# A change to a kernel

A Trainium2 kernel in Tile for eight cores. Each change is traced through the code before it is run; then its result is given, and at the end why.

## The inputs

From the reference program:

~~~python
D_MODEL = 1024
BATCH = 1
SEQ = 512
DEPTH = 2
CHUNK = 64
D_MIX = D_MODEL
GDN_HEADS = 4
GDN_HEAD_DIM = 128
GDN_WIDTH = GDN_HEADS * GDN_HEAD_DIM
GDN_CONV = 4
CONV_WIDTH = D_MIX - GDN_WIDTH
CONV_KERNEL = 31
D_FF = 2816
NORM_EPS = 1e-6
Q0 = 0
K0 = Q0 + GDN_WIDTH
V0 = K0 + GDN_WIDTH
Z0 = V0 + GDN_WIDTH
A0 = Z0 + GDN_WIDTH
B0 = A0 + GDN_HEADS
G0 = B0 + GDN_HEADS
IN_COLS = G0 + 2 * CONV_WIDTH
kernel_name = "hybrid_gdn_conformer_conv_macaron"
_drawn_inputs = setup_float32
def setup_float32(seed: int = 0) -> dict:
    key = jax.random.key(0)
    ks = jax.random.split(key, 24)
    L, D = DEPTH, D_MODEL
    nrm = lambda k, s, fan: jax.random.normal(k, s, jnp.float32) * (fan ** -0.5)
    gain = lambda k, s: 1.0 + 0.05 * jax.random.normal(k, s, jnp.float32)
    dt = jnp.exp(jax.random.uniform(ks[9], (L, GDN_HEADS), jnp.float32, math.log(1e-3), math.log(1e-1)))
    return {
        "x": jax.random.normal(ks[0], (BATCH, SEQ, D), jnp.float32),
        "ffn1_norm_pre": gain(ks[1], (L, D)),
        "ffn1_w_in": nrm(ks[2], (L, D, 2 * D_FF), D),
        "ffn1_w_out": nrm(ks[3], (L, D_FF, D), D_FF),
        "ffn1_norm_post": gain(ks[4], (L, D)),
        "mix_norm_pre": gain(ks[5], (L, D)),
        "mix_w_in": nrm(ks[6], (L, D, IN_COLS), D),
        "gdn_conv_w": nrm(ks[7], (L, GDN_CONV, 3 * GDN_WIDTH), GDN_CONV),
        "gdn_a_log": jnp.log(jax.random.uniform(ks[8], (L, GDN_HEADS), jnp.float32, 1.0, 16.0)),
        "gdn_dt_bias": dt + jnp.log(-jnp.expm1(-dt)),
        "gdn_out_norm": gain(ks[10], (L, GDN_HEAD_DIM)),
        "cm_dw_w": nrm(ks[11], (L, CONV_KERNEL, CONV_WIDTH), CONV_KERNEL),
        "cm_dw_b": 0.02 * jax.random.normal(ks[12], (L, CONV_WIDTH), jnp.float32),
        "cm_ln_g": gain(ks[13], (L, CONV_WIDTH)),
        "cm_ln_b": 0.02 * jax.random.normal(ks[14], (L, CONV_WIDTH), jnp.float32),
        "mix_w_out": nrm(ks[15], (L, D_MIX, D), D_MIX),
        "mix_norm_post": gain(ks[16], (L, D)),
        "ffn2_norm_pre": gain(ks[17], (L, D)),
        "ffn2_w_in": nrm(ks[18], (L, D, 2 * D_FF), D),
        "ffn2_w_out": nrm(ks[19], (L, D_FF, D), D_FF),
        "ffn2_norm_post": gain(ks[20], (L, D)),
        "block_norm": gain(ks[21], (L, D)),
    }
def setup_float32(seed=0):
    import zlib
    import numpy as np
    out = dict(_drawn_inputs(seed))
    spreads = {}
    factors = {'cm_ln_b': 3.093}
    for name, (base, spread) in spreads.items():
        noise = np.random.default_rng([zlib.crc32(name.encode()), seed]).standard_normal(out[name].shape)
        drawn = base * np.exp(spread * noise) if base else spread * noise
        out[name] = __import__('jax').numpy.asarray(drawn.astype(out[name].dtype))
    for name, factor in factors.items():
        out[name] = (out[name] * factor).astype(out[name].dtype)
    return out
def setup_inputs():
    return {k: jnp.asarray(v).astype(jnp.bfloat16) for k, v in setup_float32(0).items()}
~~~

## The kernel

This version passes the check below. Parts that the changes do not touch are left out, as marked.

~~~python
import ml_dtypes
import numpy as np
import concourse.bass as bass
import concourse.tile as tile
from concourse import mybir
F32 = mybir.dt.float32
BF = mybir.dt.bfloat16
ALU = mybir.AluOpType
ACTF = mybir.ActivationFunctionType
ALL8 = ("core_a", "core_b", "hbm")
GROUPS = [list(range(8))]
L = 2
D = 1024
FF = 2816
FC = FF // 8
FBLK = [(0, 128), (128, 128), (256, 96)]
EPS = 1e-6
G0 = 2056
def input_shard_spec():
    return {
        "ffn1_w_out": (None, ALL8, None),
        "ffn2_w_out": (None, ALL8, None),
        "cm_dw_w": (None, None, ALL8),
        "cm_dw_b": (None, ALL8),
        "cm_ln_g": (None, ALL8),
        "cm_ln_b": (None, ALL8),
    }
def _consts():
    i = np.arange(128)
    same = (i[:, None] // 64) == (i[None, :] // 64)
    up_strict = (same & (i[:, None] < i[None, :])).astype(np.float32)
    up_incl = (same & (i[:, None] <= i[None, :])).astype(np.float32)
    lo_strict = (same & (i[:, None] > i[None, :])).astype(np.float32)
    f = np.concatenate([up_incl, lo_strict, (up_strict - 1) * 30000, (up_incl - 1) * 30000, (1 - lo_strict) * 30000], axis=1)
    ident = np.eye(128, dtype=np.float32)
    i2 = np.concatenate([np.eye(64), np.eye(64)], axis=0)
    two = np.stack([i < 64, i >= 64], axis=1)
    b = np.concatenate([ident, i2, two], axis=1).astype(ml_dtypes.bfloat16)
    return f.astype(np.float32), b
class Recorder:
    FILL = 0.5
    HOP = {"DVE": 130, "ACT": 155, "PE": 190, "POOL": 110, "SP": 0}
    def __init__(self):
        self.ops = []
        self.touch = {}
        self.bonus = 0.0
    def region(self, ap):
# ... lines 48 to 61 left out
        return p0, p0 + dims[0][1], m
    def add(self, eng, fn, reads, writes, dur, extra=0.0, after=(), dma=0.0):
        i = len(self.ops)
        deps = {}
        for a in after:
            deps[a] = "full"
        acc = [(w, True) for w in writes] + [(r, False) for r in reads]
        regs = []
        for ap, wr in acc:
            key = ap.tensor.name
            p0, p1, m = self.region(ap)
            psum = "PSUM" in str(ap.space).upper() or "PS" == str(ap.space).split(".")[-1]
            lst = self.touch.setdefault(key, [])
            for (j, q0, q1, mm, w2) in lst:
                if not (wr or w2):
                    continue
                both_pe = psum and eng == "PE" and self.ops[j]["eng"] == "PE"
                if both_pe:
                    deps.setdefault(j, "order")
                elif q0 < p1 and p0 < q1 and (m & mm).any():
                    deps[j] = "full"
            regs.append((key, p0, p1, m, wr))
        for key, p0, p1, m, wr in regs:
            lst = self.touch[key]
            if wr:
                lst[:] = [t for t in lst if not (p0 <= t[1] and t[2] <= p1 and not (t[3] & ~m).any())]
            lst.append((i, p0, p1, m, wr))
        deps.pop(i, None)
        self.ops.append(dict(eng=eng, fn=fn, dur=dur, lat=dur + extra + self.HOP[eng], deps=deps, dma=dma,
                             bonus=self.bonus))
        return i
    def schedule(self):
        ops = self.ops
# ... lines 95 to 156 left out
        ops, fill = self.ops, {}
# ... lines 158 to 179 left out
class Engine:
    def __init__(self, rec, name, real):
        self.rec, self.name, self.real = rec, name, real
    def cost(self, method, outs, ins):
        def free(ap):
            r = 1
            for _, n in list(ap.ap)[1:]:
                r *= n
            return r
        n = max([free(a) for a in outs + ins[:1]])
        f32 = any(a.dtype == F32 for a in outs + ins[:2])
        if self.name == "PE":
            n = free(outs[0])
            return n * 0.46 * (4 if ins and ins[0].dtype == F32 else 1) + 2
        if self.name == "ACT":
            return n * 0.83 + 90
        if self.name == "DVE":
            return n * (1.04 if f32 else 0.52) + 66
        return n * (2.2 if f32 else 1.6) + 130
    def __getattr__(self, method):
        real = getattr(self.real, method)
        def f(*args, **kw):
            def is_ap(x):
                return hasattr(x, "tensor") and hasattr(x, "ap")
            outs, ins = [], []
            if "out" in kw:
                outs.append(kw["out"])
            elif args:
                outs.append(args[0])
            ins = [a for a in args[1:] if is_ap(a)]
            for k, v in kw.items():
                if is_ap(v) and k != "out":
                    (outs if k == "accum_out" else ins).append(v)
            if method == "matmul" and not kw.get("start", True):
                ins.append(outs[0])
            if method == "matmul":
                ins.sort(key=lambda a: 0 if a is kw.get("lhsT") else 1)
            i = self.rec.add(self.name, lambda: real(*args, **kw), ins, outs, self.cost(method, outs, ins))
            self.rec.ops[i]["info"] = method + " " + "/".join(a.tensor.name for a in outs) + " < " + "/".join(a.tensor.name for a in ins)
            self.rec.ops[i]["banks"] = sorted({a.tensor.name for a in outs + ins if "PSUM" in str(a.space).upper()})
            self.rec.ops[i]["opens"] = method == "transpose" or bool(kw.get("start"))
            return i
        return f
def kernel(tc, ins, outs):
    nc = tc.nc
    out = outs[0]
    rec = Recorder()
    V, S, T = Engine(rec, "DVE", nc.vector), Engine(rec, "ACT", nc.scalar), Engine(rec, "PE", nc.tensor)
    G = Engine(rec, "POOL", nc.gpsimd)
    f_tab, b_tab = _consts()
    cf_dram = nc.inline_tensor(f_tab, name="cf_tab")
    cb_dram = nc.inline_tensor(b_tab, name="cb_tab")
    sel_dram = nc.inline_tensor(np.diag([1.0, -1.0]).astype(np.float32), name="sel_tab")
    half_dram = nc.inline_tensor(np.repeat(np.eye(2), 128, axis=0).astype(np.float32), name="half_tab")
    mean_tab = np.zeros((16, 128), np.float32)
    mean_tab[0::2, 0:64] = mean_tab[1::2, 64:128] = 1.0 / 512
    mean_dram = nc.inline_tensor(mean_tab, name="mean_tab")
    nc.scalar.preload_act_table_set("natural_log_exp_and_others")
    pid = nc.sync.partition_id()
# ... lines 239 to 242 left out
    with (
        tc.sbuf_pool(name="const", bufs=1) as cp,
        tc.sbuf_pool(name="wts", bufs=1) as wp,
        tc.sbuf_pool(name="xch", bufs=1) as xp,
        tc.sbuf_pool(name="work", bufs=1) as kp,
        tc.psum_pool(name="ps", bufs=1) as pp,
    ):
        banks = [pp.tile([128, 512], F32, name=f"bank{i}") for i in range(8)]
        def bank(s, i, dt=F32):
            b = banks[4 * s + i][:]
            return b if dt == F32 else b.bitcast(dt)
        by_name = {b[:].tensor.name: b for b in banks}
        def dummy(name):
            nc.tensor.matmul(by_name[name][:, 0:128], lhsT=ident, rhs=ident, start=True, stop=True, skip_group_check=True)
        rec.dummy = dummy
        rings = {}
        def kt(shape, dt, name, bufs=2):
            if name not in rings:
                rings[name] = [0, [kp.tile(shape, dt, name=f"{name}_{i}") for i in range(bufs)]]
            r = rings[name]
            r[0] += 1
            return r[1][r[0] % bufs]
        paced = []
        def load(out, in_, eng="SP", after=(), rate=330.0, extra=1600, pace=False):
            if after:
                first = out[(slice(0, 1),) + tuple(slice(0, 1) for _ in out.shape[1:])]
                rec.add("POOL", lambda: nc.gpsimd.memset(first, 0.0), [], [first], 60, after=after)
            q = {"SP": nc.sync, "ACT": nc.scalar, "POOL": nc.gpsimd}[eng]
            nbytes = 2 * int(np.prod([n for _, n in out.ap]))
            prev = paced[-2] if pace and len(paced) > 1 else None
            box = []
            def go():
                box.append(q.dma_start(out=out, in_=in_).ins)
                if prev is not None:
                    tc.add_manual_dep(box[0], prev[1][0].name, mybir.DependencyInfo(
                        mybir.DependencyClass.Sync, mybir.DependencyReason.DATA), reason="pace")
            i = rec.add(eng, go, [], [out], 380 if eng == "SP" else 60, extra=extra,
                        after=tuple(after) + ((prev[0],) if prev else ()), dma=nbytes / rate)
            if pace:
                paced.append((i, box))
            return i
        rec.bonus = 50000.0
        xrow = []
        for s in range(2):
            t = cp.tile([32, D], BF, name=f"xrow{s}")
            load(t[:], ins["x"][0, bass.ds(pid * 32 + s * 256, 32), :])
            xrow.append(t)
        cb = cp.tile([128, 194], BF, name="cb")
        load(cb[:], cb_dram[:, :], eng="ACT")
        ident, i2, two = cb[:, 0:128], cb[:, 128:192], cb[:, 192:194]
        gains = ["ffn1_norm_pre", "ffn1_norm_post", "mix_norm_pre", "mix_norm_post",
                 "ffn2_norm_pre", "ffn2_norm_post", "block_norm"]
        prow0 = cp.tile([16, 128], BF, name="prow0")
        prow = cp.tile([96, 128], BF, name="prow")
        for i, nme in enumerate(gains):
            load(prow[i * 16 - 16:i * 16, :] if i else prow0[:], ins[nme][:, :].rearrange("l (b c) -> (l b) c", c=128),
                 eng="SP" if i else "ACT")
        W = {}
        wins = {w: (wp.tile([128, 8, 2 * FC], BF, name=f"win{w}"), wp.tile([128, 3, D], BF, name=f"wout{w}")) for w in (1, 2)}
        wmix = wp.tile([128, 8, 706], BF, name="wmix")
        wmo = wp.tile([128, 2, D], BF, name="wmo")
        wmg = wp.tile([128, 2, D], BF, name="wmg")
        def gate_once(after):
            left = [after]
            return lambda: left.pop() if left else ()
        def load_ffn(l, w, after=(), pace=True):
# ... lines 309 to 314 left out
            def go(h):
                return load(win[:, h * 4:h * 4 + 4, 0:FC], src[:, h * 4:h * 4 + 4, bass.ds(pid * FC, FC)], after=gate(), pace=pace)
            def up(h):
                return load(win[:, h * 4:h * 4 + 4, FC:2 * FC], src[:, h * 4:h * 4 + 4, bass.ds(pid * FC + FF, FC)], after=gate(), pace=pace)
            def wo():
                load(wout[:, 0:2, :], wsrc[0:256, :].rearrange("(b p) c -> p b c", p=128), after=gate(), pace=pace)
                return load(wout[0:96, 2, :], wsrc[256:352, :], after=gate(), pace=pace)
            return [lambda: go(0), lambda: go(1), lambda: up(0), lambda: up(1), wo]
        def load_mix(l, after=()):
# ... lines 324 to 327 left out
            def cols(dst, off, n):
                return lambda: load(wm[:, :, dst:dst + n], src[:, :, bass.ds(off, n)], after=gate(), pace=pace)
            def wout():
                load(wo[:, 0, :], ins["mix_w_out"][l, bass.ds(head * 128, 128), :], pace=pace)
                for p in (0, 64):
                    load(wo[p:p + 64, 1, :], ins["mix_w_out"][l, bass.ds(pid * 64 + 512, 64), :], pace=pace)
# ... lines 334 to 340 left out
        rec.bonus = 0.0
        tm = cp.tile([128, 2], F32, name="tm")
        load(tm[:], half_dram[bass.ds(half * 128, 128), :], extra=5000)
        cf = cp.tile([128, 640], F32, name="cf")
        load(cf[:], cf_dram[:, :])
        triu, trils, caps, floors = cf[:, 0:128], cf[:, 128:256], cf[:, 256:512], cf[:, 512:640]
        crow = cp.tile([24, 128], BF, name="crow")
        for l in range(L):
            for i in range(3):
                load(crow[l * 12 + i * 4:l * 12 + i * 4 + 4, :],
                     ins["gdn_conv_w"][l, :, bass.ds(head * 128 + i * 512, 128)], extra=5000)
        mrow = cp.tile([40, 128], BF, name="mrow")
        V.memset(mrow[:], 0.0)
        for l in range(L):
            load(mrow[l * 16:l * 16 + 16, 0:64], ins["cm_dw_w"][l, 0:31:2, :], extra=5000)
            load(mrow[l * 16:l * 16 + 15, 64:128], ins["cm_dw_w"][l, 1:31:2, :], extra=5000)
        load(mrow[32:34, :], ins["gdn_out_norm"][:, :], extra=5000)
        for i, nme in enumerate(("cm_dw_b", "cm_ln_g", "cm_ln_b")):
            for p in (0, 64):
                load(mrow[34 + 2 * i:36 + 2 * i, p:p + 64], ins[nme][:, :], extra=5000)
        arow = cp.tile([1, 4], BF, name="arow")
        for l in range(L):
            load(arow[:, l:l + 1], ins["gdn_a_log"][l:l + 1, bass.ds(head, 1)], extra=5000)
            load(arow[:, 2 + l:3 + l], ins["gdn_dt_bias"][l:l + 1, bass.ds(head, 1)], extra=5000)
        sel = cp.tile([2, 2], F32, name="sel")
        load(sel[:], sel_dram[:, :], extra=5000)
        mean16 = cp.tile([16, 128], F32, name="mean16")
        load(mean16[:], mean_dram[:, :], extra=5000)
        ones_d = cp.tile([128, 128], BF, name="ones_d")
        V.memset(ones_d[:], 1.0 / 1024)
        zero_id = cp.tile([128, 2, 128], BF, name="zero_id")
        V.memset(zero_id[:, 0], 0.0)
        V.tensor_copy(zero_id[:, 1], ident)
        ones_h = cp.tile([128, 128], BF, name="ones_h")
        V.memset(ones_h[:], 1.0 / 128)
        ones1 = cp.tile([128, 128], BF, name="ones1")
        V.memset(ones1[:], 1.0)
        epsc = cp.tile([128, 1], F32, name="epsc")
        V.memset(epsc[:], EPS)
        onec = cp.tile([128, 1], F32, name="onec")
        V.memset(onec[:], 1.0)
        gn = cp.tile([128, 7, 2, 8], F32, name="gn")
        pt = bank(0, 3, BF)
        T.transpose(pt[:, 0:16], prow0[:], ident[0:16, 0:16])
        V.tensor_copy(gn[:, 0].rearrange("p l b -> p (l b)"), pt[:, 0:16])
        pt = bank(1, 3, BF)
        T.transpose(pt[:, 0:96], prow[:], ident[0:96, 0:96])
        V.tensor_copy(gn[:, 1:7].rearrange("p a l b -> p (a l b)"), pt[:, 0:96])
        for i in (1, 5):
            V.tensor_scalar(gn[:, i], gn[:, i], 0.5, None, ALU.mult)
        cw = cp.tile([128, 24], F32, name="cw")
        mw = cp.tile([128, 40], F32, name="mw")
        diag = cp.tile([128, 24, 128], BF, name="diag")
        cdiag = cp.tile([128, 32, 64], BF, name="cdiag")
        hp = cp.tile([128, 4], F32, name="hp")
        def mixer_consts():
            pt = bank(1, 2, BF)
            T.transpose(pt[:, 0:24], crow[:], ident[0:24, 0:24])
            T.transpose(pt[:, 64:104], mrow[:], ident[0:40, 0:40])
            V.tensor_copy(cw[:], pt[:, 0:24])
            V.tensor_copy(mw[:], pt[:, 64:104])
            pa = bank(1, 1)
            T.matmul(pa[:, 0:4], lhsT=ones1[0:1, :], rhs=arow[:], start=True, stop=True)
            S.activation(hp[:, 0:2], pa[:, 0:2], ACTF.Exp)
            V.tensor_scalar(hp[:, 0:2], hp[:, 0:2], -1.0, None, ALU.mult)
            V.tensor_copy(hp[:, 2:4], pa[:, 2:4])
        def mixer_diags(l):
            for i in range(3):
                d = slice(l * 12 + i * 4, l * 12 + i * 4 + 4)
                G.tensor_tensor(diag[:, d], ident[:, None, :].to_broadcast([128, 4, 128]),
                                cw[:, d, None].to_broadcast([128, 4, 128]), ALU.mult)
            for i in range(2):
                d = slice(l * 16 + i * 8, l * 16 + i * 8 + 8)
                G.tensor_tensor(cdiag[:, d], i2[:, None, :].to_broadcast([128, 8, 64]),
                                mw[:, d, None].to_broadcast([128, 8, 64]), ALU.mult)
        agx = xp.tile([128, 2, 8, 8, 32], BF, name="agx")
        ag = [agx[:, s] for s in range(2)]
        a2a = [xp.tile([128, 8, 256], BF, name=f"a2a{s}")[:] for s in range(2)]
        stat = xp.tile([16, 512], F32, name="stat")
        sx = xp.tile([128, 8, 128], BF, name="sx")
        yall = [xp.tile([128, 2, D], BF, name=f"yall{s}")[:] for s in range(2)]
        shared = [agx[:]] + a2a + [stat[:], sx[:]] + yall
        with tc.collective(replica_groups=GROUPS, shared_outs=shared, sems=30) as cc:
            slots = iter(cc.sems)
            def bcast(dst, src, **pat):
                sem = next(slots)
                inc = []
                big = src.shape[0] > 2
                send = rec.add("POOL", lambda: inc.append(cc.remote_dma_broadcast_einops(dst, src, remote_sem=sem, **pat)),
                               [src], [], 120, extra=700, dma=1456 / (1 if src.free_size() >= 256 else 2) if big else 50)
                return rec.add("POOL", lambda: cc.wait_inc(sem, inc[0], acquire=[dst]), [], [dst], 60, extra=60,
                               after=[send])
            def sig(dst, src, lo=0, hi=128):
                tmp = dst
                S.activation(tmp, src, ACTF.Exp, scale=-1.0)
                S.activation(tmp, tmp, ACTF.Ln, bias=onec[lo:hi])
                S.activation(dst, tmp, ACTF.Exp, scale=-1.0)
            def rms(src, dst_of, tag, bk):
                sq = kt([128, 8, 32], BF, name=f"sq{tag}", bufs=1)
                S.activation(sq[:], src, ACTF.Square)
                ps = bank(tag, bk)
                for b in range(8):
                    T.matmul(ps[:, 0:32], lhsT=ones_d[:], rhs=sq[:, b, :], start=(b == 0), stop=(b == 7))
                r = kt([128, 32], F32, name=f"rstd{tag}", bufs=1)
                S.activation(r[:], ps[:, 0:32], ACTF.Ln, bias=epsc[:])
                S.activation(r[:], r[:], ACTF.Exp, scale=-0.5)
                dst_of(r[:, None, :].to_broadcast([128, 8, 32]))
            def pre_norm(s, i, x, g):
                xg = kt([128, 8, 32], F32, name=f"xg{s}", bufs=1)
                xn = kt([128, 8, 32], BF, name=f"xn{s}", bufs=1)
                V.tensor_tensor(xg[:], x[:], g, ALU.mult)
                def fin(r):
                    V.tensor_tensor(xn[:], xg[:], r, ALU.mult)
                    last_op.append(bcast(ag[s].rearrange("p r b t -> p r (b t)"), xn[:].rearrange("p b t -> p (b t)"),
                          repeat="R p f -> S p R f"))
                last_op = []
                rms(x[:], fin, s, 3)
                return last_op[0]
# ... lines 459 to 466 left out
                def fin(r):
                    V.tensor_tensor(hg[:], hg[:], r, ALU.mult)
                    V.tensor_tensor(xo[:], x[:], hg[:], ALU.add)
# ... lines 470 to 477 left out
            def gain(name, l):
                return gn[:, gains.index(name), l, :, None].to_broadcast([128, 8, 32])
            def out_bank(a2s, q, o):
                dst = a2s[:, :, 2 * q:2 * q + 2, :].rearrange("p s d t -> p d s t")
                src = o.rearrange("p (d s t) -> p d s t", d=2, s=8)
                if q % 2 == 0:
                    S.copy(dst, src)
                else:
                    V.tensor_copy(dst, src)
            def scatter(s, i, a2s):
                bcast(a2a[s], a2s[:].rearrange("p s d t -> p s (d t)"), rearrange="R p S f -> S p R f")
            def ffn(s, l, w, i):
# ... lines 490 to 508 left out
                oo = [bank(s, q) for q in (3, 0, 1, 2)]
                for fb, (f0, m) in enumerate(FBLK):
                    for q in range(4):
                        for j in range(2):
                            b = 2 * q + j
                            T.matmul(oo[q][:, j * 256:j * 256 + 256], lhsT=wout[0:m, fb, b * 128:b * 128 + 128],
                                     rhs=hts[fb][0:m, :], start=(fb == 0 and j == 0), stop=(fb == 2), skip_group_check=True)
                        if fb == 2:
                            out_bank(a2s, q, oo[q])
                scatter(s, i, a2s)
            hq = cp.tile([128, 3, 3 + 256], BF, name="hq")
            glub = cp.tile([128, 30 + 514], BF, name="glub")
            V.memset(glub[:], 0.0)
            lb = cp.tile([128, 2, 2], F32, name="lb")
            V.memset(lb[:], float(np.log(128.0)))
            hi, lo = slice(64, 128), slice(0, 64)
            def mix(l):
                wm, wo = W["mix", l]
                def pb(i, dt=F32):
                    return bank(0, i, dt)
                def tl(shape, dt, name, bufs=1):
                    return kt(shape, dt, f"{name}_m", bufs)
                def block(dst, c0, m, s=None):
                    for b in range(8):
                        rhs = agx[:, s, :, b, :] if s is not None else agx[:, bass.ds(pe_half, 1), :, b, :]
                        T.matmul(dst, lhsT=wm[:, b, c0:c0 + m], rhs=rhs, start=(b == 0), stop=(b == 7))
                p0, p1, p2, p3 = pb(0), pb(1), pb(2), pb(3)
                for i in range(3):
                    dst = (p0[:, 0:256], p0[:, 256:512], p1[:, 0:256])[i]
                    block(dst, i * 128, 128)
                    (V.tensor_copy if i == 1 else S.copy)(hq[:, i, 3:259], dst)
                    for b in range(8):
                        T.matmul(p2[:, i * 4:i * 4 + 3], lhsT=wm[:, b, i * 128:i * 128 + 128], rhs=agx[:, 0, 7, b, 29:32],
                                 start=(b == 0), stop=(b == 7))
                tail = V.tensor_scalar(hq[:, :, 0:3], p2[:, 0:12].rearrange("p (i t) -> p i t", i=3)[:, :, 0:3], tm[:, 1:2], None, ALU.mult)
                for i in range(2):
                    j = V.tensor_scalar(wmg[:, i], wo[:, 0], tm[:, i:i + 1], None, ALU.mult)
                    rec.ops[j]["deps"][tail] = "full"
                gcl = tl([128, 256], F32, "gcl")
                block(p3[:, 0:256], 512, 128, 0)
                V.tensor_scalar(gcl[lo], p3[hi, 0:256], -40.0, None, ALU.max)
                block(p3[:, 256:512], 576, 128, 1)
                V.tensor_scalar(gcl[hi], p3[lo, 256:512], -40.0, None, ALU.max)
                block(p2[0:2, 256:512], 704, 2)
                abr = tl([2, 256], F32, "abr")
                V.tensor_copy(abr[:], p2[0:2, 256:512])
                block(p1[:, 256:512], 384, 128)
                zc = tl([128, 256], F32, "zc")
                V.tensor_scalar(zc[:], p1[:, 256:512], -40.0, None, ALU.max)
                vc = tl([128, 2, 384], F32, "vc")
                sl = tl([128, 2, 384], F32, "sl")
                qk = tl([128, 2, 256], F32, "qk")
                for u in range(2):
# ... lines 562 to 572 left out
                x = tl([128, 2, 2], F32, "gx")
                V.tensor_scalar(x[:, :, 0], pab[:, 0:4:2], hp[:, 2 + l:3 + l], None, ALU.add)
                V.tensor_copy(x[:, :, 1], pab[:, 1:4:2])
                mn = tl([128, 2, 2], F32, "gmn")
                V.scalar_tensor_tensor(mn[:], x[:], -1.0, x[:], ALU.mult, ALU.min)
                S.activation(mn[:], mn[:], ACTF.Exp)
                S.activation(mn[:], mn[:], ACTF.Ln, bias=onec[:])
                sp = tl([128, 2, 2], F32, "gsp")
                V.scalar_tensor_tensor(sp[:], x[:], 0.0, mn[:], ALU.max, ALU.add)
                V.tensor_copy(lb[:, :, 1], sp[:, :, 1])
                g = tl([128, 2], F32, "gg")
                V.tensor_scalar(g[:], sp[:, :, 0], hp[:, l:l + 1], None, ALU.mult)
                gb = tl([128, 2, 128], F32, "gb")
                V.tensor_copy(gb[:], g[:, :, None].to_broadcast([128, 2, 128]))
                pg = pb(6)
                T.matmul(pg[:, 256:258], lhsT=triu, rhs=g[:], start=True, stop=True)
# ... lines 589 to 598 left out
                for u in range(2):
                    gr = pg[:, u * 128:u * 128 + 128]
                    V.scalar_tensor_tensor(du[:, u], gr[:, None, :].to_broadcast([128, 2, 128]), gcol[:, u:u + 1],
                                           caps.rearrange("p (a c) -> p a c", a=2), ALU.subtract, ALU.min)
                    V.scalar_tensor_tensor(dl[:, u], gr, gcol[:, u:u + 1], floors, ALU.subtract, ALU.max)
                S.activation(du[:], du[:], ACTF.Exp)
                S.activation(dl[:], dl[:], ACTF.Exp, scale=-1.0)
                S.activation(egr[:], pg[:, 0:256], ACTF.Exp)
                gs = tl([128, 256], F32, "gs")
                sig(gs[:], gcl[:])
                pc = pb(7)
                for s, h in enumerate((lo, hi)):
                    t0 = s * 256
                    V.tensor_tensor(glub[lo, 30 + t0:30 + t0 + 256], p3[h, t0:t0 + 256], gs[h], ALU.mult)
                    G.tensor_copy(glub[hi, 29 + t0:29 + t0 + 256], glub[lo, 30 + t0:30 + t0 + 256])
                    for j in range(16):
                        T.matmul(pc[h, 0:256], lhsT=cdiag[:, l * 16 + j, :], rhs=glub[:, t0 + 2 * j:t0 + 2 * j + 256],
                                 start=(j == 0), stop=(j == 15))
                uu = tl([128, 2, 256], BF, "uu")
                S.activation(uu[:, 0], pc[:, 0:256], ACTF.Identity, bias=mw[:, 34 + l:35 + l])
                S.activation(uu[:, 1], pc[:, 0:256], ACTF.Square, bias=mw[:, 34 + l:35 + l])
                pst = pb(3)
                T.matmul(pst[0:2, :], lhsT=two, rhs=uu[:].rearrange("p a t -> p (a t)"), start=True, stop=True)
                sst = tl([2, 512], F32, "sst")
                S.copy(sst[:], pst[0:2, :])
                bcast(stat[:], sst[:], repeat="R p f -> S (R p) f")
                sg = tl([128, 256], F32, "sg")
                sig(sg[:], zc[:])
                zs = tl([128, 256], F32, "zs")
                V.scalar_tensor_tensor(zs[:], zc[:], mw[:, 32 + l:33 + l], sg[:], ALU.mult, ALU.mult)
                pm = pb(3)
                T.matmul(pm[:, :], lhsT=mean16[:], rhs=stat[:], start=True, stop=True)
                mu = tl([128, 512], F32, "mu")
                S.copy(mu[:, 0:256], pm[:, 0:256])
                S.activation(mu[:, 256:512], pm[:, 0:256], ACTF.Square)
                var = tl([128, 256], F32, "var")
                y = tl([128, 256], F32, "y")
                V.tensor_tensor(y[:], uu[:, 0], mu[:, 0:256], ALU.subtract)
                V.tensor_tensor(var[:], pm[:, 256:512], mu[:, 256:512], ALU.subtract)
                V.tensor_scalar(var[:], var[:], 0.0, EPS, ALU.max, ALU.add)
                S.activation(var[:], var[:], ACTF.Ln)
                S.activation(var[:], var[:], ACTF.Exp, scale=-0.5)
                V.tensor_tensor(y[:], y[:], var[:], ALU.mult)
                V.tensor_scalar(y[:], y[:], mw[:, 36 + l:37 + l], mw[:, 38 + l:39 + l], ALU.mult, ALU.add)
                V.tensor_scalar(y[:], y[:], -40.0, None, ALU.max)
                sg2 = tl([128, 256], F32, "sg2")
                sig(sg2[:], y[:])
                catc = tl([128, 256], BF, "catc")
                V.tensor_tensor(catc[:], y[:], sg2[:], ALU.mult)
                ss = tl([128, 2, 2], F32, "ss")
                jk = tl([128, 2, 256], BF, "jk")
                for i in range(2):
                    for u in range(2):
                        c = slice(i * 128, i * 128 + 128)
                        if i == 0:
                            S.activation(jk[:, u, c], qk[:, u, c], ACTF.Square, accum_out=ss[:, u, i:i + 1])
                        else:
                            V.scalar_tensor_tensor(jk[:, u, c], qk[:, u, c], 1.0, qk[:, u, c], ALU.mult, ALU.mult,
                                                   accum_out=ss[:, u, i:i + 1])
                S.activation(ss[:], ss[:], ACTF.Ln, bias=epsc[:])
                V.tensor_tensor(ss[:], ss[:], lb[:], ALU.add)
                S.activation(ss[:], ss[:], ACTF.Exp, scale=-0.5)
                kq = tl([128, 2, 2, 128], BF, "kq")
                ptr = pb(0, BF)
                t4 = tl([128, 2, 2, 128], BF, "t4")
                pA = pb(1)
                for u in range(2):
                    V.tensor_scalar(kq[:, u, 0], qk[:, u, 128:256], ss[:, u, 1:2], None, ALU.mult)
                    S.activation(kq[:, u, 1], qk[:, u, 0:128], ACTF.Copy, scale=ss[:, u, 0:1])
                    for i in range(2):
                        T.transpose(ptr[:, (u * 2 + i) * 128:(u * 2 + i) * 128 + 128], kq[:, u, i], ident)
                    src = ptr[:, u * 256:u * 256 + 256].rearrange("p (a c) -> p a c", a=2)
                    if u == 0:
                        S.copy(t4[:, u], src)
# ... lines 673 to 677 left out
                TT = tl([128, 2, 128], BF, "TT", 2)
                for u in range(2):
                    V.tensor_tensor(Xs[:, u, 0], pAv[:, u, 0], du[:, u, 0], ALU.mult)
                    V.tensor_tensor(Xs[:, u, 1], pAv[:, u, 0], dl[:, u], ALU.mult)
                G.tensor_tensor(TT[:], ident[:, None, :].to_broadcast([128, 2, 128]), Xs[:, :, 0], ALU.subtract)
                qkt = tl([128, 2, 128], BF, "qkt")
                kw = tl([128, 2, 128], BF, "kw")
                kd = tl([128, 2, 128], BF, "kd")
                qd = tl([128, 256], BF, "qd")
                bv = tl([128, 2, 128], BF, "bv")
                exn = tl([128, 2], F32, "exn")
                sb = tl([128, 2], F32, "sb")
                V.tensor_tensor(qkt[:], pAv[:, :, 1], du[:, :, 1], ALU.mult)
                V.tensor_scalar(exn[:], ex[:, 0:2], -1.0, None, ALU.mult)
                G.tensor_tensor(kw[:], kq[:, :, 0], exn[:, :, None].to_broadcast([128, 2, 128]), ALU.mult)
                G.tensor_tensor(kd[:], kq[:, :, 0], ex[:, 2:4, None].to_broadcast([128, 2, 128]), ALU.mult)
                S.activation(sb[:], sp[:, :, 1], ACTF.Exp, scale=-0.5)
                for u in range(2):
                    V.scalar_tensor_tensor(bv[:, u], vc[:, u, 256:384], sb[:, u:u + 1], sl[:, u, 256:384],
                                           ALU.mult, ALU.mult)
                G.tensor_tensor(qd[:].rearrange("p (u c) -> p u c", u=2), t4[:, :, 1],
                                egr[:].rearrange("p (u c) -> p u c", u=2), ALU.mult)
                for lev in range(6):
# ... lines 701 to 713 left out
                    if lev > 0:
# ... lines 715 to 719 left out
                        TT = Tn
# ... lines 721 to 766 left out
                oz = tl([128, 256], F32, "oz")
                V.tensor_tensor(oz[:], oT[:, 0:256], zs[:], ALU.mult)
                r = tl([128, 256], F32, "orr")
                S.activation(r[:], pr[:, 0:256], ACTF.Ln, bias=epsc[:])
                S.activation(r[:], r[:], ACTF.Exp, scale=-0.5)
                catg = tl([128, 256], BF, "catg")
                V.tensor_tensor(catg[:], oz[:], r[:], ALU.mult)
                for s, h in enumerate((lo, hi)):
                    a2s = kt([128, 8, 8, 32], BF, name=f"a2s{s}", bufs=1)
                    for q in range(4):
                        o = pb(((7, 3, 2, 4), (5, 1, 6, 0))[s][q])
                        for j in range(2):
                            bs = slice((2 * q + j) * 128, (2 * q + j) * 128 + 128)
                            T.matmul(o[:, j * 256:j * 256 + 256], lhsT=wo[h, 1, bs], rhs=catc[h], start=(j == 0), stop=False,
                                     skip_group_check=True)
                        for j in range(2):
                            bs = slice((2 * q + j) * 128, (2 * q + j) * 128 + 128)
                            T.matmul(o[:, j * 256:j * 256 + 256], lhsT=wmg[:, s, bs], rhs=catg[:], start=False, stop=True,
                                     skip_group_check=True)
                        out_bank(a2s, q, o)
                    scatter(s, 1, a2s)
            def run(fs):
                for f in fs:
                    f()
            X = [None, None]
            def streams():
                for s in range(2):
                    rec.bonus = 0.0 if s else 5000.0
                    yield s
                rec.bonus = 0.0
# ... lines 797 to 850 left out
~~~

## The check

Each version is built for the chip and then run in the instruction-level simulator with its race detector on. The run must end, and the outputs must be finite and agree with the reference within bounds. A version can fail by a data race, a semaphore race, a deadlock, NaN or inf, wrong values, a read of memory that it has not written, or a refusal by the build. The simulator fills memory that was never written with NaN and refuses most reads of bytes that still belong to an earlier tile. Tile gives a tile its slot at its first write; tiles of one tag take their slots in the order in which the code first writes them, while other ready work may be reordered; a deadlock over slots is found when the kernel is built. The race detector takes semaphore waits and drains, with what follows from them, as order. Queue order serves between TensorE's matmuls and transposes, except in the row-tile case below; on another engine it does not order a compute instruction's write after an earlier compute instruction's read, whatever the distance. It also counts as data races, when nothing orders them, two engines on one PSUM bank and 32-partition quadrant, reads included; two matmuls from different row tiles of one tiling mode into one bank and quadrant; and two Pool instructions in which different Q7 cores both read or both write the same 16 partitions, the cores being counted from each operand's start partition. A wait on an engine's compute instruction covers its earlier compute instructions. Most reads of SBUF or PSUM bytes last written under another tensor's name are refused, padding included.

## Change 1, to the kernel above

~~~diff
--- before.py
+++ after.py
@@ -34,7 +34,7 @@
     f = np.concatenate([up_incl, lo_strict, (up_strict - 1) * 30000, (up_incl - 1) * 30000, (1 - lo_strict) * 30000], axis=1)
     ident = np.eye(128, dtype=np.float32)
     i2 = np.concatenate([np.eye(64), np.eye(64)], axis=0)
-    two = np.stack([i < 64, i >= 64], axis=1)
+    two = np.stack([i < 64, i >= 64, i < 0, i < 0, i < 0, i < 0, i < 64, i >= 64], axis=1)
     b = np.concatenate([ident, i2, two], axis=1).astype(ml_dtypes.bfloat16)
     return f.astype(np.float32), b
 class Recorder:
@@ -190,10 +190,12 @@
         f32 = any(a.dtype == F32 for a in outs + ins[:2])
         if self.name == "PE":
             n = free(outs[0])
-            return n * 0.46 * (4 if ins and ins[0].dtype == F32 else 1) + 2
+            return max(n * 0.46 * (4 if ins and ins[0].dtype == F32 else 1) + 2, 15)
         if self.name == "ACT":
             return n * 0.83 + 90
         if self.name == "DVE":
+            if method in ("tensor_scalar", "tensor_copy") and not any("PSUM" in str(a.space).upper() for a in outs + ins[:1]):
+                return n * (0.52 if f32 else 0.26) + 130
             return n * (1.04 if f32 else 0.52) + 66
         return n * (2.2 if f32 else 1.6) + 130
     def __getattr__(self, method):
@@ -231,8 +233,10 @@
     cb_dram = nc.inline_tensor(b_tab, name="cb_tab")
     sel_dram = nc.inline_tensor(np.diag([1.0, -1.0]).astype(np.float32), name="sel_tab")
     half_dram = nc.inline_tensor(np.repeat(np.eye(2), 128, axis=0).astype(np.float32), name="half_tab")
-    mean_tab = np.zeros((16, 128), np.float32)
-    mean_tab[0::2, 0:64] = mean_tab[1::2, 64:128] = 1.0 / 512
+    mean_tab = np.zeros((8, 2, 2, 2, 128), np.float32)
+    for k in range(2):
+        mean_tab[:, k, 0, k, 0:64] = mean_tab[:, k, 1, k, 64:128] = 1.0 / 512
+    mean_tab = mean_tab.reshape(32, 256).astype(ml_dtypes.bfloat16)
     mean_dram = nc.inline_tensor(mean_tab, name="mean_tab")
     nc.scalar.preload_act_table_set("natural_log_exp_and_others")
     pid = nc.sync.partition_id()
@@ -287,9 +291,9 @@
             t = cp.tile([32, D], BF, name=f"xrow{s}")
             load(t[:], ins["x"][0, bass.ds(pid * 32 + s * 256, 32), :])
             xrow.append(t)
-        cb = cp.tile([128, 194], BF, name="cb")
+        cb = cp.tile([128, 200], BF, name="cb")
         load(cb[:], cb_dram[:, :], eng="ACT")
-        ident, i2, two = cb[:, 0:128], cb[:, 128:192], cb[:, 192:194]
+        ident, i2, two = cb[:, 0:128], cb[:, 128:192], cb[:, 192:200]
         gains = ["ffn1_norm_pre", "ffn1_norm_post", "mix_norm_pre", "mix_norm_post",
                  "ffn2_norm_pre", "ffn2_norm_post", "block_norm"]
         prow0 = cp.tile([16, 128], BF, name="prow0")
@@ -349,23 +353,25 @@
             for i in range(3):
                 load(crow[l * 12 + i * 4:l * 12 + i * 4 + 4, :],
                      ins["gdn_conv_w"][l, :, bass.ds(head * 128 + i * 512, 128)], extra=5000)
-        mrow = cp.tile([40, 128], BF, name="mrow")
+        mrow = cp.tile([72, 128], BF, name="mrow")
         V.memset(mrow[:], 0.0)
         for l in range(L):
             load(mrow[l * 16:l * 16 + 16, 0:64], ins["cm_dw_w"][l, 0:31:2, :], extra=5000)
             load(mrow[l * 16:l * 16 + 15, 64:128], ins["cm_dw_w"][l, 1:31:2, :], extra=5000)
-        load(mrow[32:34, :], ins["gdn_out_norm"][:, :], extra=5000)
+            load(mrow[32 + l * 16 + 1:48 + l * 16, 0:64], ins["cm_dw_w"][l, 1:31:2, :], extra=5000)
+            load(mrow[32 + l * 16:48 + l * 16, 64:128], ins["cm_dw_w"][l, 0:31:2, :], extra=5000)
+        load(mrow[64:66, :], ins["gdn_out_norm"][:, :], extra=5000)
         for i, nme in enumerate(("cm_dw_b", "cm_ln_g", "cm_ln_b")):
             for p in (0, 64):
-                load(mrow[34 + 2 * i:36 + 2 * i, p:p + 64], ins[nme][:, :], extra=5000)
+                load(mrow[66 + 2 * i:68 + 2 * i, p:p + 64], ins[nme][:, :], extra=5000)
         arow = cp.tile([1, 4], BF, name="arow")
         for l in range(L):
             load(arow[:, l:l + 1], ins["gdn_a_log"][l:l + 1, bass.ds(head, 1)], extra=5000)
             load(arow[:, 2 + l:3 + l], ins["gdn_dt_bias"][l:l + 1, bass.ds(head, 1)], extra=5000)
         sel = cp.tile([2, 2], F32, name="sel")
         load(sel[:], sel_dram[:, :], extra=5000)
-        mean16 = cp.tile([16, 128], F32, name="mean16")
-        load(mean16[:], mean_dram[:, :], extra=5000)
+        mean32 = cp.tile([32, 2, 128], BF, name="mean32")
+        load(mean32[:].rearrange("p a c -> p (a c)"), mean_dram[:, :], extra=5000)
         ones_d = cp.tile([128, 128], BF, name="ones_d")
         V.memset(ones_d[:], 1.0 / 1024)
         zero_id = cp.tile([128, 2, 128], BF, name="zero_id")
@@ -389,16 +395,16 @@
         for i in (1, 5):
             V.tensor_scalar(gn[:, i], gn[:, i], 0.5, None, ALU.mult)
         cw = cp.tile([128, 24], F32, name="cw")
-        mw = cp.tile([128, 40], F32, name="mw")
+        mw = cp.tile([128, 72], F32, name="mw")
         diag = cp.tile([128, 24, 128], BF, name="diag")
-        cdiag = cp.tile([128, 32, 64], BF, name="cdiag")
+        cdiag = cp.tile([128, 32, 128], BF, name="cdiag")
         hp = cp.tile([128, 4], F32, name="hp")
         def mixer_consts():
             pt = bank(1, 2, BF)
             T.transpose(pt[:, 0:24], crow[:], ident[0:24, 0:24])
-            T.transpose(pt[:, 64:104], mrow[:], ident[0:40, 0:40])
+            T.transpose(pt[:, 64:136], mrow[:], ident[0:72, 0:72])
             V.tensor_copy(cw[:], pt[:, 0:24])
-            V.tensor_copy(mw[:], pt[:, 64:104])
+            V.tensor_copy(mw[:], pt[:, 64:136])
             pa = bank(1, 1)
             T.matmul(pa[:, 0:4], lhsT=ones1[0:1, :], rhs=arow[:], start=True, stop=True)
             S.activation(hp[:, 0:2], pa[:, 0:2], ACTF.Exp)
@@ -410,13 +416,14 @@
                 G.tensor_tensor(diag[:, d], ident[:, None, :].to_broadcast([128, 4, 128]),
                                 cw[:, d, None].to_broadcast([128, 4, 128]), ALU.mult)
             for i in range(2):
-                d = slice(l * 16 + i * 8, l * 16 + i * 8 + 8)
-                G.tensor_tensor(cdiag[:, d], i2[:, None, :].to_broadcast([128, 8, 64]),
-                                mw[:, d, None].to_broadcast([128, 8, 64]), ALU.mult)
+                for par in range(2):
+                    d = l * 16 + i * 8
+                    G.tensor_tensor(cdiag[:, d:d + 8, par * 64:par * 64 + 64], i2[:, None, :].to_broadcast([128, 8, 64]),
+                                    mw[:, par * 32 + d:par * 32 + d + 8, None].to_broadcast([128, 8, 64]), ALU.mult)
         agx = xp.tile([128, 2, 8, 8, 32], BF, name="agx")
         ag = [agx[:, s] for s in range(2)]
         a2a = [xp.tile([128, 8, 256], BF, name=f"a2a{s}")[:] for s in range(2)]
-        stat = xp.tile([16, 512], F32, name="stat")
+        stat = xp.tile([32, 2, 256], BF, name="stat")
         sx = xp.tile([128, 8, 128], BF, name="sx")
         yall = [xp.tile([128, 2, D], BF, name=f"yall{s}")[:] for s in range(2)]
         shared = [agx[:]] + a2a + [stat[:], sx[:]] + yall
@@ -425,7 +432,7 @@
             def bcast(dst, src, **pat):
                 sem = next(slots)
                 inc = []
-                big = src.shape[0] > 2
+                big = src.shape[0] > 4
                 send = rec.add("POOL", lambda: inc.append(cc.remote_dma_broadcast_einops(dst, src, remote_sem=sem, **pat)),
                                [src], [], 120, extra=700, dma=1456 / (1 if src.free_size() >= 256 else 2) if big else 50)
                 return rec.add("POOL", lambda: cc.wait_inc(sem, inc[0], acquire=[dst]), [], [dst], 60, extra=60,
@@ -517,10 +524,10 @@
                             out_bank(a2s, q, oo[q])
                 scatter(s, i, a2s)
             hq = cp.tile([128, 3, 3 + 256], BF, name="hq")
-            glub = cp.tile([128, 30 + 514], BF, name="glub")
+            glub = cp.tile([128, 15 + 256], BF, name="glub")
             V.memset(glub[:], 0.0)
             lb = cp.tile([128, 2, 2], F32, name="lb")
-            V.memset(lb[:], float(np.log(128.0)))
+            V.memset(lb[:], float(128.0 ** -0.5))
             hi, lo = slice(64, 128), slice(0, 64)
             def mix(l):
                 wm, wo = W["mix", l]
@@ -545,9 +552,13 @@
                     j = V.tensor_scalar(wmg[:, i], wo[:, 0], tm[:, i:i + 1], None, ALU.mult)
                     rec.ops[j]["deps"][tail] = "full"
                 gcl = tl([128, 256], F32, "gcl")
-                block(p3[:, 0:256], 512, 128, 0)
+                for s in range(2):
+                    for par in range(2):
+                        c = par * 256 + s * 128
+                        for b in range(8):
+                            T.matmul(p3[:, c:c + 128], lhsT=wm[:, b, 512 + par * 64:640 + par * 64],
+                                     rhs=agx[:, s, :, b, par:32:2], start=(b == 0), stop=(b == 7))
                 V.tensor_scalar(gcl[lo], p3[hi, 0:256], -40.0, None, ALU.max)
-                block(p3[:, 256:512], 576, 128, 1)
                 V.tensor_scalar(gcl[hi], p3[lo, 256:512], -40.0, None, ALU.max)
                 block(p2[0:2, 256:512], 704, 2)
                 abr = tl([2, 256], F32, "abr")
@@ -579,7 +590,7 @@
                 S.activation(mn[:], mn[:], ACTF.Ln, bias=onec[:])
                 sp = tl([128, 2, 2], F32, "gsp")
                 V.scalar_tensor_tensor(sp[:], x[:], 0.0, mn[:], ALU.max, ALU.add)
-                V.tensor_copy(lb[:, :, 1], sp[:, :, 1])
+                S.activation(lb[:, :, 1], sp[:, :, 1], ACTF.Exp, scale=-0.5)
                 g = tl([128, 2], F32, "gg")
                 V.tensor_scalar(g[:], sp[:, :, 0], hp[:, l:l + 1], None, ALU.mult)
                 gb = tl([128, 2, 128], F32, "gb")
@@ -607,39 +618,40 @@
                 gs = tl([128, 256], F32, "gs")
                 sig(gs[:], gcl[:])
                 pc = pb(7)
-                for s, h in enumerate((lo, hi)):
-                    t0 = s * 256
-                    V.tensor_tensor(glub[lo, 30 + t0:30 + t0 + 256], p3[h, t0:t0 + 256], gs[h], ALU.mult)
-                    G.tensor_copy(glub[hi, 29 + t0:29 + t0 + 256], glub[lo, 30 + t0:30 + t0 + 256])
-                    for j in range(16):
-                        T.matmul(pc[h, 0:256], lhsT=cdiag[:, l * 16 + j, :], rhs=glub[:, t0 + 2 * j:t0 + 2 * j + 256],
-                                 start=(j == 0), stop=(j == 15))
+                for par, h in enumerate((lo, hi)):
+                    V.tensor_tensor(glub[h, 15:271], p3[h, par * 256:par * 256 + 256], gs[h], ALU.mult)
+                for j in range(16):
+                    T.matmul(pc[:, 0:256], lhsT=cdiag[:, l * 16 + j, :], rhs=glub[:, j:j + 256], start=(j == 0), stop=(j == 15))
                 uu = tl([128, 2, 256], BF, "uu")
-                S.activation(uu[:, 0], pc[:, 0:256], ACTF.Identity, bias=mw[:, 34 + l:35 + l])
-                S.activation(uu[:, 1], pc[:, 0:256], ACTF.Square, bias=mw[:, 34 + l:35 + l])
+                S.activation(uu[:, 0], pc[:, 0:256], ACTF.Identity, bias=mw[:, 66 + l:67 + l])
+                S.activation(uu[:, 1], pc[:, 0:256], ACTF.Square, bias=mw[:, 66 + l:67 + l])
                 pst = pb(3)
-                T.matmul(pst[0:2, :], lhsT=two, rhs=uu[:].rearrange("p a t -> p (a t)"), start=True, stop=True)
-                sst = tl([2, 512], F32, "sst")
-                S.copy(sst[:], pst[0:2, :])
-                bcast(stat[:], sst[:], repeat="R p f -> S (R p) f")
+                for k in range(2):
+                    T.matmul(pst[0:4, 0:256], lhsT=two[:, k * 4:k * 4 + 4], rhs=uu[:, k], start=(k == 0), stop=(k == 1))
+                sst = tl([4, 2, 256], BF, "sst")
+                S.copy(sst[:, 0], pst[0:4, 0:256])
+                V.tensor_tensor(sst[:, 1], pst[0:4, 0:256], sst[:, 0], ALU.subtract)
+                bcast(stat[:].rearrange("p a t -> p (a t)"), sst[:].rearrange("p a t -> p (a t)"), repeat="R p f -> S (R p) f")
                 sg = tl([128, 256], F32, "sg")
                 sig(sg[:], zc[:])
                 zs = tl([128, 256], F32, "zs")
-                V.scalar_tensor_tensor(zs[:], zc[:], mw[:, 32 + l:33 + l], sg[:], ALU.mult, ALU.mult)
+                V.scalar_tensor_tensor(zs[:], zc[:], mw[:, 64 + l:65 + l], sg[:], ALU.mult, ALU.mult)
                 pm = pb(3)
-                T.matmul(pm[:, :], lhsT=mean16[:], rhs=stat[:], start=True, stop=True)
-                mu = tl([128, 512], F32, "mu")
-                S.copy(mu[:, 0:256], pm[:, 0:256])
-                S.activation(mu[:, 256:512], pm[:, 0:256], ACTF.Square)
+                for k in range(2):
+                    for part in range(2):
+                        T.matmul(pm[:, k * 256:k * 256 + 256], lhsT=mean32[:, k, :], rhs=stat[:, part], start=(part == 0),
+                                 stop=(part == 1))
+                mu2 = tl([128, 256], F32, "mu2")
+                S.activation(mu2[:], pm[:, 0:256], ACTF.Square)
                 var = tl([128, 256], F32, "var")
                 y = tl([128, 256], F32, "y")
-                V.tensor_tensor(y[:], uu[:, 0], mu[:, 0:256], ALU.subtract)
-                V.tensor_tensor(var[:], pm[:, 256:512], mu[:, 256:512], ALU.subtract)
+                V.tensor_tensor(y[:], uu[:, 0], pm[:, 0:256], ALU.subtract)
+                V.tensor_tensor(var[:], pm[:, 256:512], mu2[:], ALU.subtract)
                 V.tensor_scalar(var[:], var[:], 0.0, EPS, ALU.max, ALU.add)
                 S.activation(var[:], var[:], ACTF.Ln)
                 S.activation(var[:], var[:], ACTF.Exp, scale=-0.5)
                 V.tensor_tensor(y[:], y[:], var[:], ALU.mult)
-                V.tensor_scalar(y[:], y[:], mw[:, 36 + l:37 + l], mw[:, 38 + l:39 + l], ALU.mult, ALU.add)
+                V.tensor_scalar(y[:], y[:], mw[:, 68 + l:69 + l], mw[:, 70 + l:71 + l], ALU.mult, ALU.add)
                 V.tensor_scalar(y[:], y[:], -40.0, None, ALU.max)
                 sg2 = tl([128, 256], F32, "sg2")
                 sig(sg2[:], y[:])
@@ -656,8 +668,8 @@
                             V.scalar_tensor_tensor(jk[:, u, c], qk[:, u, c], 1.0, qk[:, u, c], ALU.mult, ALU.mult,
                                                    accum_out=ss[:, u, i:i + 1])
                 S.activation(ss[:], ss[:], ACTF.Ln, bias=epsc[:])
-                V.tensor_tensor(ss[:], ss[:], lb[:], ALU.add)
                 S.activation(ss[:], ss[:], ACTF.Exp, scale=-0.5)
+                V.tensor_tensor(ss[:], ss[:], lb[:], ALU.mult)
                 kq = tl([128, 2, 2, 128], BF, "kq")
                 ptr = pb(0, BF)
                 t4 = tl([128, 2, 2, 128], BF, "t4")
@@ -686,14 +698,12 @@
                 qd = tl([128, 256], BF, "qd")
                 bv = tl([128, 2, 128], BF, "bv")
                 exn = tl([128, 2], F32, "exn")
-                sb = tl([128, 2], F32, "sb")
                 V.tensor_tensor(qkt[:], pAv[:, :, 1], du[:, :, 1], ALU.mult)
                 V.tensor_scalar(exn[:], ex[:, 0:2], -1.0, None, ALU.mult)
                 G.tensor_tensor(kw[:], kq[:, :, 0], exn[:, :, None].to_broadcast([128, 2, 128]), ALU.mult)
                 G.tensor_tensor(kd[:], kq[:, :, 0], ex[:, 2:4, None].to_broadcast([128, 2, 128]), ALU.mult)
-                S.activation(sb[:], sp[:, :, 1], ACTF.Exp, scale=-0.5)
                 for u in range(2):
-                    V.scalar_tensor_tensor(bv[:, u], vc[:, u, 256:384], sb[:, u:u + 1], sl[:, u, 256:384],
+                    V.scalar_tensor_tensor(bv[:, u], vc[:, u, 256:384], lb[:, u, 1:2], sl[:, u, 256:384],
                                            ALU.mult, ALU.mult)
                 G.tensor_tensor(qd[:].rearrange("p (u c) -> p u c", u=2), t4[:, :, 1],
                                 egr[:].rearrange("p (u c) -> p u c", u=2), ALU.mult)
@@ -771,14 +781,16 @@
                 S.activation(r[:], r[:], ACTF.Exp, scale=-0.5)
                 catg = tl([128, 256], BF, "catg")
                 V.tensor_tensor(catg[:], oz[:], r[:], ALU.mult)
-                for s, h in enumerate((lo, hi)):
+                for s in range(2):
                     a2s = kt([128, 8, 8, 32], BF, name=f"a2s{s}", bufs=1)
                     for q in range(4):
                         o = pb(((7, 3, 2, 4), (5, 1, 6, 0))[s][q])
                         for j in range(2):
                             bs = slice((2 * q + j) * 128, (2 * q + j) * 128 + 128)
-                            T.matmul(o[:, j * 256:j * 256 + 256], lhsT=wo[h, 1, bs], rhs=catc[h], start=(j == 0), stop=False,
-                                     skip_group_check=True)
+                            for par, h in enumerate((lo, hi)):
+                                T.matmul(o[:, j * 256 + par:j * 256 + 256:2], lhsT=wo[h, 1, bs],
+                                         rhs=catc[h, s * 128:s * 128 + 128], start=(j == 0 and par == 0), stop=False,
+                                         skip_group_check=True)
                         for j in range(2):
                             bs = slice((2 * q + j) * 128, (2 * q + j) * 128 + 128)
                             T.matmul(o[:, j * 256:j * 256 + 256], lhsT=wmg[:, s, bs], rhs=catg[:], start=False, stop=True,
~~~

### Trace

1. Hunks in order.
- `_consts`: `two` grows from 2 to 8 columns, so `cb` is [128, 200].
- `cost`: figures for PE and DVE change. These feed the schedule only.
- `mean_tab`: [32, 256] in bf16. `mean16` becomes `mean32` [32, 2, 128].
- `mrow` goes from 40 to 72 rows, `mw` to 72 columns, and `cdiag` to [128, 32, 128].
- `mixer_consts` and `mixer_diags`: wider transpose, four Pool products for `cdiag` per layer.
- `stat` is [32, 2, 256] bf16 and `sst` is [4, 2, 256] bf16. The threshold for `big` is 4.
- `glub` is [128, 271]. `lb` holds a factor instead of a logarithm.
- GLU blocks: bank 3 is filled by token parity instead of by half.
- Conv: 16 matmuls onto all 128 partitions of bank 7. The Pool shift copy is gone.
- Statistics: two matmuls into `pst`, four into `pm`. `mu` becomes `mu2`.
- `ss`: multiplied by `lb` after the Exp. `sb` is removed.
- Output projection: per bank `o`, two K=64 matmuls per `j`, with column step 2.

2. Constants. `np.stack` of eight boolean columns gives [128, 8], and 128 + 64 + 8 = 200, which matches `cb` and `cb[:, 192:200]`. Columns 0:4 are (lo, hi, 0, 0) and columns 4:8 are (0, 0, lo, hi). The table for the mean has 8·2·2 = 32 rows and 2·128 columns, matching `mean32`. Row order is (R, k, par), the same order as `S (R p)` with p = 2k + par. Its middle axis is k again, so `mean32[:, 0]` picks rows p = 0, 1 and `mean32[:, 1]` picks p = 2, 3. 1/512 is exact in bf16. These agree.

3. `mrow`: is any row read unwritten? `V.memset(mrow[:], 0.0)` covers all 72 rows. For l = 0, rows 33:48 take 15 rows of `1:31:2` and rows 32:48 take 16 rows of `0:31:2`. For l = 1 they are 49:64 and 48:64. Rows 64:66, 66:68, 68:70 and 70:72 follow. The reads `mw[:, 64 + l]`, `66 + l`, `68 + l` and `70 + l` match. The transpose writes 72 bf16 columns from 64 on, with a 72×72 identity. The count is even and word-aligned.

4. Conv arithmetic. Even tokens sit on partitions 0-63 of `glub` and odd tokens on 64-127, from column 15. For output t = 2n, tap 2j reads token 2(n−15+j), which is column n + j on lo. Tap 2j+1 reads the odd token at the same column on hi. So par 0 wants `0:31:2` on lo and `1:31:2` on hi, which is rows 0:32. For t = 2n+1, tap 2j falls on hi at column n + j, and tap 2j−1 on lo. So hi takes `0:31:2` and lo takes `1:31:2` displaced by one row, as loaded. At j = 15, columns 15:271 end exactly at the tile's end. Columns 0:15 hold the memset's zeros and nothing later writes them.

5. GLU columns. With par 0, `wm` columns 512:640 put values on lo and gates on hi. With par 1, columns 576:704 put gates on lo and values on hi. `gcl[lo]` reads `p3[hi, 0:256]` and `gcl[hi]` reads `p3[lo, 256:512]`. The product for par reads `p3[h, par * 256:...]` with `gs[h]`: values in both cases. The moving operand is 8 × 16 = 128 columns, and c takes 0, 256, 128, 384. Each group is closed before the next one's start clears the bank's bits. All four use K=128, so there is a single row tile.

6. Statistics. `pst[0:4, 0:256]` accumulates k = 0 and k = 1 over K=128. `sst[:, 1]` is the remainder after bf16 rounding, so the pair keeps the precision. The broadcast makes 8·4 = 32 rows of 512, and `stat` has exactly that. Does ACT reading `pm[:, 0:256]` for `mu2` collide with VectorE reading `pm` for `y`? `add` in `Recorder` makes no edge between two reads, but Tile serialises any same-bank pair of two engines within a tensor, so it does not. Each VectorE instruction here has only one PSUM input.

7. `ss`. Before, exp(−0.5·(ln(ss+eps) + lb)). Now exp(−0.5·ln(ss+eps))·lb, with lb equal to 128^−0.5 in column 0 and exp(−0.5·sp) in column 1. The values are equal. `lb[:, u, 1:2]` equals the old `sb`, and it is written earlier in the same layer. No name is left undefined.

8. Space. `cdiag` adds 4096 bytes per partition. `glub` frees 546, while `stat`, `mu` and `sst` free 1024 each. `mw` adds 128 and `cb` adds 12. The net is about 0.6 KiB, and the total cannot be formed from the printed lines.

9. Output projection. Old: for s = 0 every K=64 matmul used `wo[lo, 1, bs]` into banks 7, 3, 2, 4; for s = 1 every one used `wo[hi, 1, bs]` into banks 5, 1, 6, 0. No bank received both row tiles from this loop. New, at s = 0, q = 0, j = 0, with o = bank 7:
   - par 0: `lhsT=wo[0:64, 1, 0:128]`, `rhs=catc[0:64, 0:128]`, output `o[:, 0:256:2]`, start.
   - par 1: `lhsT=wo[64:128, 1, 0:128]`, `rhs=catc[64:128, 0:128]`, output `o[:, 1:256:2]`.

   Numerically this is sound: the start clears the bank's bits once, the odd columns then find clear bits and overwrite, and `wmg` accumulates. An fp32 step of 2 reaches the right tokens.

10. Are the two ordered? The stationary operand's start partition sets the row tile, so par 0 is at row 0 and par 1 at row 64, both with 64 rows and all 128 columns: one tiling mode, two row tiles. Both write bank 7 in all four quadrants. Disjoint columns do not help, since the Trainium skill's PSUM page says that a different address in the same bank and quadrant still collides, and that two TensorE writes from different row tiles of one tiling mode into one bank and quadrant raise the error.

11. Could a wait lie between them? In `add`, two PE touches of one PSUM tensor give only `deps.setdefault(j, "order")`, which is queue order. Both read `catc`, ready before par 0, and each reads its own half of `wo`, loaded by its own DMA; a wait for these operands does not cover the par 0 matmul. Tile too leaves two TensorE instructions on queue order, which does not serve across row tiles of one tiling mode. The left-out `schedule` might put a dummy or another matmul between them, but a PE instruction in the gap is no semaphore wait or drain.

12. Repetition. At j = 1 the pair recurs on columns 256:512 of bank 7, and par 1 of j = 0 also precedes par 0 of j = 1 across row tiles. The last trip, s = 1, q = 3 on bank 0, is the same. So every bank in both layers has the pair, and no schedule avoids it.

13. Weighing. The conv by parity, the statistics, the scales and the constants hold up, and no build rule appears broken. The remaining fault is certain: the `for par, h in enumerate((lo, hi))` matmuls put two row tiles into one PSUM bank and quadrant with nothing but queue order between them. The forecast is a data race reported at the output projection of the first layer's mixer.

Verdict before the run: it fails with a data race (chance of passing: 5 in 100).

### Result

The version failed with a data race.

~~~text
concourse.bass_interp.WorkerRaceCondition: Worker process crashed during simulation: 1 (exit code 1), 2 (exit code 1), 3 (exit code 1), 4 (exit code 1), 8 (exit code 1)
Worker 1 raised bass_rust.PsumBankConflict: PSUM bank conflict (core 0): PE WRITE(bank3_119) and the earlier PE WRITE(bank3_119) both use PSUM bank 3, partitions 0-31, and nothing orders them: the earlier instruction is PE instruction #1382 and engine PE is only synchronized with PE instructions through #1348. PSUM collision: two Tensor Engine matmuls from different row tiles (stationary operands at SBUF partitions 0 and 64, tiling mode 64x128) write the same PSUM bank quadrant (partitions 0-127 and 0-127) without ordering. The PE array runs different row tiles of one tiling mode concurrently; [cut]
Prior Instruction I-1284 :  PE Matmult wait:S[DVE_88]>=125 out=[dt.float32@bank3_119_set:[[512, 128], [2, 128]]] in=[dt.bfloat16@catc_m_0_227_set:[[256, 64], [1, 128]], dt.bfloat16@wmo_134_set+1280:[[2048, 64], [1, 128]]] start_tensor_calc=True stop_tensor_calc=False tile_size=(64, 128) tile_position=(0, 0) ldweights=False  layer=timed_kernel
Current Instruction I-1293 :  PE Matmult out=[dt.float32@bank3_119_set+1:[[512, 128], [2, 128]]] in=[dt.bfloat16@catc_m_0_227_set+16384:[[256, 64], [1, 128]], dt.bfloat16@wmo_134_set+132352:[[2048, 64], [1, 128]]] start_tensor_calc=False stop_tensor_calc=False tile_size=(64, 128) tile_position=(64, 0) ldweights=False  layer=timed_kernel
Prior Instruction Traceback:
File "kernel.py", line 861, in kernel
rec.schedule()
File "kernel.py", line 155, in schedule
ops[i]["fn"]()
File "kernel.py", line 219, in <lambda>
i = self.rec.add(self.name, lambda: real(*args, **kw), ins, outs, self.cost(method, outs, ins))
Current Instruction Trace
~~~

## Trying a fix

Steps 9 to 12 found it: `bank3_119` is s = 0, q = 1, `wmo` offset 1280 is j = 0, and tile positions (0, 0) and (64, 0) are its two parities. Both parities need one K=128 matmul, which zero-padded `catc` permits because `wo[:, 1]` repeats its rows; the column-step output must go.

~~~diff
--- before.py
+++ after.py
@@ -527,4 +527,6 @@
             glub = cp.tile([128, 15 + 256], BF, name="glub")
             V.memset(glub[:], 0.0)
+            catc = cp.tile([128, 512], BF, name="catc")
+            V.memset(catc[:], 0.0)
             lb = cp.tile([128, 2, 2], F32, name="lb")
             V.memset(lb[:], float(128.0 ** -0.5))
@@ -656,6 +658,6 @@
                 sg2 = tl([128, 256], F32, "sg2")
                 sig(sg2[:], y[:])
-                catc = tl([128, 256], BF, "catc")
-                V.tensor_tensor(catc[:], y[:], sg2[:], ALU.mult)
+                for par, h in enumerate((lo, hi)):
+                    V.tensor_tensor(catc[h, par:512:2], y[h], sg2[h], ALU.mult)
                 ss = tl([128, 2, 2], F32, "ss")
                 jk = tl([128, 2, 256], BF, "jk")
@@ -788,8 +790,6 @@
                         for j in range(2):
                             bs = slice((2 * q + j) * 128, (2 * q + j) * 128 + 128)
-                            for par, h in enumerate((lo, hi)):
-                                T.matmul(o[:, j * 256 + par:j * 256 + 256:2], lhsT=wo[h, 1, bs],
-                                         rhs=catc[h, s * 128:s * 128 + 128], start=(j == 0 and par == 0), stop=False,
-                                         skip_group_check=True)
+                            T.matmul(o[:, j * 256:j * 256 + 256], lhsT=wo[:, 1, bs], rhs=catc[:, s * 256:s * 256 + 256],
+                                     start=(j == 0), stop=False, skip_group_check=True)
                         for j in range(2):
                             bs = slice((2 * q + j) * 128, (2 * q + j) * 128 + 128)
~~~

Every projection matmul now uses K=128, so no second row tile remains. Column 2c + par of `catc` holds one parity on its own 64 partitions and the memset's zero on the others, so the sum is the old one. The padding survives both layers. The tile grows by 512 bytes per partition, and the space total is not printed; a later fault could also have been hidden. Both risks look small. Chance of passing: 87 in 100.

The patched version passed the check.

The pass confirms that the K=128 matmul with padded `catc` closes the race and fits in SBUF; the patched version was not run on a chip. It cures the fault and gives up the two row tiles and their column-step output. The cause's "need one K=128 matmul" and "must go" are too strong: separate banks, or a wait covering the first matmul, could also serve. No other printed place has the slip.

## Why change 1 failed

The deciding rule, in the Trainium skill's PSUM page and in the message, is that row tiles of one tiling mode may not share a bank and quadrant unordered. Before the change, `wo[lo, ...]` served s = 0 and `wo[hi, ...]` served s = 1, in different banks. A chip can be harmed too where the two overlap: the page measured error 1004 at four or more fp32 columns, and here there are 128.

The trace in hindsight. Steps 9 to 11 decided it, before the result was known: the two K=64 matmuls, their row tiles and the missing wait. Step 11's last clause is too broad: a PE instruction in the gap may carry a semaphore wait, and one that covers the first matmul would order the pair. So step 12's "no schedule avoids it" does not follow from the printed code; the message settles it for the reported pair in this schedule. The first-layer placing in step 13 is likely, as the message names no layer of the model. The patched version keeps the parity convolution, statistics and scale changes, and its pass settles for the simulator the doubts closed in steps 2 to 7.

To carry over. When a change splits work between matmuls in different row tiles of one tiling mode, such as stationary operands of 64 rows that start at partitions 0 and 64, check whether both write the same PSUM bank and quadrant with no wait between them that covers the first: disjoint columns and TensorE queue order do not separate two row tiles of one tiling mode.
